# A change to a kernel

A Trainium2 kernel in raw Bass. Each change is traced through the code before it is run; then its result is given, and at the end why.

## The inputs

From the reference program:

~~~python
D_MODEL = 1024
BATCH = 1
SEQ = 1024
DEPTH = 1
MIX_WIDTH = D_MODEL
PLE_DIM = 256
DA_WIDTH = MIX_WIDTH // 2
DA_HEADS = 4
DA_V_DIM = DA_WIDTH // DA_HEADS
DA_HEAD_DIM = DA_V_DIM // 2
ROT_DIM = DA_HEAD_DIM // 4
ROPE_THETA = 500000.0
Q_BLOCK = 128
HG_WIDTH = MIX_WIDTH - DA_WIDTH
HG_HEADS = 4
HG_KEY_DIM = HG_WIDTH // HG_HEADS
HG_VAL_DIM = HG_WIDTH // HG_HEADS
CHUNK = 64
D_FF = 2816
CONV_WIDTH = 3
EPS = 1e-6
IN_SPLIT_SIZES = (
    DA_HEADS * 2 * DA_HEAD_DIM,
    DA_HEADS * 2 * DA_HEAD_DIM,
    DA_HEADS * DA_V_DIM,
    HG_HEADS * HG_KEY_DIM,
    HG_HEADS * HG_KEY_DIM,
    HG_HEADS * HG_KEY_DIM,
    HG_HEADS * HG_VAL_DIM,
    HG_HEADS * HG_VAL_DIM,
)
IN_COLS = sum(IN_SPLIT_SIZES)
IN_SPLIT_POINTS = tuple(int(c) for c in np.cumsum(IN_SPLIT_SIZES)[:-1])
HEAD_DIM = 64
CONV_HEADS = 4
ATTN_HEADS = 8
SGU_HEADS = 4
CONV_W = CONV_HEADS * HEAD_DIM
ATTN_W = ATTN_HEADS * HEAD_DIM
SGU_W = SGU_HEADS * HEAD_DIM
D_MIX = CONV_W + ATTN_W + SGU_W
def setup_inputs(seed=0):
    out = dict(first_inputs(seed))
    for name, value in second_inputs(seed + 1).items():
        if name != "x":
            out[name + "_2"] = value
    return out
def setup_inputs(seed=0):
    import zlib
    import numpy as np
    out = dict(_drawn_inputs(seed))
    spreads = {}
    factors = {'lam_q1': 64.0,
     'hg_lb_gamma': 3.104,
     'ffn_conv_b': 5.149,
     'norm_ple_g': 6.537,
     'q_norm_g_2': 5.144,
     'k_norm_g_2': 7.132,
     'sgu_norm_g_2': 6.376,
     'sgu_b_2': 4.696,
     'norm3_g_2': 36.358}
    for name, (base, spread) in spreads.items():
        noise = np.random.default_rng([zlib.crc32(name.encode()), seed]).standard_normal(out[name].shape)
        drawn = base * np.exp(spread * noise) if base else spread * noise
        out[name] = jnp.asarray(drawn.astype(out[name].dtype))
    for name, factor in factors.items():
        out[name] = (out[name] * factor).astype(out[name].dtype)
    return out
~~~

## The kernel

This version passes the check below. Parts that the changes do not touch are left out, as marked.

~~~python
import itertools
from contextlib import ExitStack
import numpy as np
import concourse.bass as bass
from concourse import mybir
F32 = mybir.dt.float32
F32R = mybir.dt.float32r
I32 = mybir.dt.int32
ALU = mybir.AluOpType
ACT = mybir.ActivationFunctionType
AX_X = mybir.AxisListType.X
P = 128
T = 1024
HALF = 512
KT = 8
# ... lines 16 to 22 left out
HEADS = 4
# ... lines 24 to 30 left out
for _name, _n in (("norm_mix", 8), ("norm_ffn", 8), ("norm_ple", 8), ("final", 8), ("norm1", 8),
                  ("norm2", 8), ("norm3", 8), ("conv_w0", FT), ("conv_w1", FT), ("conv_w2", FT),
                  ("conv_b", FT), ("conv2_w0", 2), ("conv2_w1", 2), ("conv2_w2", 2), ("qn", 1),
                  ("kn", 1), ("sgu_g", 2), ("subln", 1), ("hgn", 1), ("gamma0", 8), ("gamma1", 8),
# ... lines 35 to 40 left out
for _name, _n in (("fin_n1", 8), ("subln", 1), ("qn", 1), ("neg_lam", 1), ("lb", 8), ("omlb", 8),
# ... lines 42 to 45 left out
U_DA = 0
U_HG = U_DA + 3 * HEADS
U_OUT = U_HG + 5 * HEADS
U_OUTH = U_OUT + KT
# ... lines 50 to 58 left out
N_MIX = 0
N_DA = 1
N_HG = N_DA + HEADS
N_FFN = N_HG + HEADS
N_PLE = N_FFN + 1
N_FIN = N_PLE + 1
N_1 = N_FIN + 1
N_QK = N_1 + 1
# ... lines 67 to 72 stand in the diff
H_MIX, H_PLE, H_1, H_3 = range(0, 4 * KT, KT)
E_A22, E_S1, E_S3, E_A11, E_S2, E_A12, E_S4 = range(7)
# ... lines 75 to 83 left out
class Plan:
    def __init__(self, turn, groups, pairs, entry0, full0, pair0, group0, order, late_order, switch):
# ... lines 86 to 100 left out
        self.index = {kind: n for n, kind in enumerate(self.kinds)}
        self.slot = [(order if n < switch else late_order)[n % 4] for n in range(self.entries)]
        self.before = [max([m for m in range(n) if self.slot[m] == self.slot[n]], default=None)
                       for n in range(self.entries)]
# ... lines 105 to 111 left out
    def entry(self, q, i):
        return self.entry0 + self.index["pair", q, i]
    def down_entry(self, g, c):
        return self.entry0 + self.index["down", g, c]
    def emb_entry(self, v, h):
        return self.entry0 + self.index["emb", v, h]
# ... lines 118 to 126 left out
def first_loads(ff, q, g=None, c=None):
    before = 0 if ff is FF1 else FF1.n_pairs + 2 * FF1.groups
    if g is not None:
# ... lines 130 to 149 left out
def da_fill(h):
    return (U_DA + 3 * h + 4, 3) if h + 1 < HEADS else (U_HG + 1, 2)
# ... lines 152 to 156 left out
def da_calm(u):
    h, n = divmod(u - U_DA - 6, 3)
# ... lines 159 to 161 left out
def hg_fill(h):
    return (U_HG + 5 * (h + 1), 3)
# ... lines 164 to 168 left out
def out_fill():
    return [[]] * 5 + filling(U_OUT, KT, 2 * LEVELS - 1, HEADS, 0, 51)
def out_bank(j, hf):
    return 6 + hf if j % 2 and j < 6 else hf
def out_tail():
    return [filling(U_OUT, KT, 1, HEADS, a, b)[0] for a, b in ((51, 55), (55, 60), (60, 64))]
# ... lines 175 to 182 left out
def bass_two_blocks(nc, io):
    ctx = ExitStack()
    with ctx:
        def at(name, cols, off, dt=F32, parts=P):
            shape = [parts, *cols] if isinstance(cols, tuple) else [parts, cols]
            return nc.alloc_sbuf_tensor_at(name, shape, dt, offset=SBUF_BASE + off)
        def sem(name):
            return ctx.enter_context(nc.semaphore(name))
# ... lines 191 to 197 stand in the diff
        mix = at("mix", (KT, T), 128 * KB)
        w_raw = at("w_raw", (2, T), 160 * KB)
# ... lines 200 to 213 left out
        SM_END = VEC_END + (4 * NDER + 31) // 32 * 32
        rows = at("rows", (2, 16), SM_END)
        dsum = at("dsum", (2, 2, KT), SM_END + 128)
        rsm = at("rsm", P, SM_END + 256)
        guard = at("guard", P, SM_END + 256 + 512)
        one = cst[:, 0:1]
        invf = cst[:, 4:5]
# ... lines 221 to 226 stand in the diff
        dq = [at("dq_even", (2, T), S0), at("dq_odd", (2, T), 144 * KB)]
        dqs = [[at(f"dqs{m}_even", T, (152 + 4 * m) * KB, F32R) for m in range(2)],
# ... lines 229 to 329 left out
            return tile[:, r // 2, r % 2 * HALF:(r % 2 + 1) * HALF]
        ps = ctx.enter_context(nc.psum_tensor("ps", [P, 8, HALF], F32))
# ... lines 332 to 337 stand in the diff
        w_in = [sem(f"w_in{s}") for s in range(2)]
        w_hi_done = sem("w_hi_done")
# ... lines 340 to 351 left out
        st_var = sem("st_var")
# ... lines 353 to 358 stand in the diff
        act_step = sem("act_step")
# ... lines 360 to 387 left out
        mix_ready = sem("mix_ready")
# ... lines 389 to 462 left out
        def _(sp_):
            sp_.dma_start(vec[:, :], io["vec"]).then_inc(vec_in, 16)
            for k in range(KT):
                sp_.dma_start(x[:, k, :], io["x"][:, k, :]).then_inc(x_in[k], 16)
                if k < 2:
                    sp_.dma_start(w_raw[:, k, :], io["w_mix"][k]).then_inc(w_in[k], 16)
# ... lines 469 to 473 left out
            def load_mix(u):
                sp_.wait_ge(w_split, u - 1)
                sp_.dma_start(w_raw[:, u % 2, :], io["w_mix"][u]).then_inc(w_in[u % 2], 16)
            for u in range(2, 4):
                load_mix(u)
# ... lines 479 to 487 left out
            def swap_rows(h, i):
                t = 1 - i
                sp_.wait_ge(acc_free, half_no(U_DA + 3 * h + i, 1))
                if i:
                    sp_.wait_ge(qk_ready, 2 * h + 1)
                elif h > 1:
                    sp_.wait_ge(st_sum, N_DA + h - 1)
# ... lines 495 to 499 left out
            def pad_queries(h):
                sp_.wait_ge(qk_high, 4 * h + 4)
                sp_.wait_ge(scored, 2 * KT * h)
# ... lines 503 to 516 stand in the diff
                def load(i, s, u):
                    sp_.wait_ge(w_split, u - 1)
                    sp_.dma_start(w_raw[:, s, 0:cols[s]],
                                  src[bass.ds(2 * i + s + skip, 1), :, 0:cols[s]].rearrange("u p n -> (u p) n")
                                  ).then_inc(w_in[s], 16)
                with sp_.Fori(first, n // 2, 1) as i:
                    for s in range(2):
                        load(i, s, u0 + 2 * i + s)
            def load_quarter(ff, name, q, i):
                n = ff.pair0 + q
                if q == 0 and i % 2 and ff.turn == 0:
                    sp_.wait_ge(w_split, U_OUT)
# ... lines 529 to 540 left out
                else:
                    sp_.wait_ge(e_lo, ff.entry(q - 1, E_A22) + 1)
# ... lines 543 to 549 stand in the diff
                sp_.dma_start(w_raw[:, u % 2, 0:HALF], io["w_out"][k]).then_inc(w_in[u % 2], 16)
                if k == 1:
                    sp_.wait_ge(acc_full, half_no(U_OUT - 1, 1))
                    for j in range(KT):
                        sp_.dma_start(xpart[j][:, :], io["x"][:, KORD[j], :]).then_inc(x_in[j], 16)
                    load_quarter(FF1, "w_gu", 0, 3)
# ... lines 556 to 614 left out
            weights("w_ple", U_PLE, KT, first=1, skip=NE)
            weights("w_mix2", U_SB, U_OUT2 - U_SB)
            weights("w_out2", U_OUT2, KT)
            feed_forward_weights(FF2, "w_f1", "w_f2", "p2", "w_ple2", U_PLE2)
            weights("w_ple2", U_PLE2, KT, first=1, skip=NE)
            sp_.wait_ge(out_done, 16 * KT)
        @block.gpsimd
        def _(pool):
# ... lines 623 to 629 left out
            def split(u0, n, cols=(T, T)):
                def one_unit(u, s, turn, high_there, calm=None):
                    if not high_there:
# ... lines 633 to 636 left out
                        nc.gpsimd.tensor_tensor(w_hi[:, s, 0:cols[s]], w_raw[:, s, 0:cols[s]],
                                                zero.to_broadcast([P, cols[s]]), ALU.add).then_inc(w_hi_done, 1)
# ... lines 639 to 643 left out
                if u0 == 0:
# ... lines 645 to 649 left out
                    for u in range(n, U_OUT):
                        one_unit(u, u % 2, u // 2, u > U_HG + 4, da_calm(u) if u < U_HG + 5 else None)
# ... lines 652 to 729 left out
            split(U_DA, 6)
            split(U_OUT, KT, (HALF, HALF))
# ... lines 732 to 738 left out
        def _(pe):
            mm = nc.tensor.matmul
            def k_step(u, hf, k, s, hi, lo, nk, bank=None, free=None):
                bank = hf if bank is None else bank
                if k == 0 and hf == 0:
                    pe.wait_ge(w_split, u + 1)
                if k == 0 and free is not None:
# ... lines 746 to 756 left out
            def gemm_half(u, hf, s, hi, lo, nk, wait_k=None, first=0, end=None):
                for k in range(first, nk if end is None else end):
# ... lines 759 to 764 left out
            def fill_out(slot):
                for u, hf, k in slot:
                    if u == U_OUT and hf == 0:
                        pe.wait_ge(f_lo, F_MIX + k + 1)
                    j = u - U_OUT
                    if k == 0 and j == 1:
                        pe.wait_ge(mix_ready, 2 * HEADS - 1)
# ... lines 772 to 799 left out
            def head_bcast(n):
                pe.wait_ge(st_inv, n + 1)
# ... lines 802 to 809 left out
                last.then_inc(st_bc, 1)
# ... lines 811 to 825 left out
            def row_bcast(n, bank, src=rsm):
                pe.wait_ge(st_inv, n + 1)
                for c in (0, 4, 1, 5, 2, 6, 3, 7):
                    rows_ = slice(64 * (c // 4), 64 * (c // 4) + 64)
                    last = mm(ps[:, bank + c // 4, (c % 4) * P:(c % 4 + 1) * P],
                              ident[rows_, 16 * c:16 * c + 1].to_broadcast([64, P]), src[rows_, :],
                              start=True, stop=True)
                last.then_inc(st_bc, 1)
# ... lines 834 to 912 left out
            def feed_forward(ff, of, u_last, n_stat, ss_count):
# ... lines 914 to 930 left out
                for q in range(1, ff.n_pairs):
                    for i in range(7):
# ... lines 933 to 935 left out
                        if q == 1 and i == 0:
                            pe.wait_ge(acc_free, half_no(u_last, 1))
                            row_bcast(n_stat, 2)
# ... lines 939 to 955 left out
            row_bcast(N_MIX, 5)
# ... lines 957 to 959 left out
            mm(ps[:, 7, 0:2], one[0:64, :].to_broadcast([64, P]), der[0:64, DER["lamp"]:DER["lamp"] + 2],
# ... lines 961 to 994 left out
            def values_turned(h):
                pe.wait_ge(acc_free, half_no(U_DA + 3 * h + 2, 1))
# ... lines 997 to 1001 left out
            for t in (1, 0):
                pe.wait_ge(acc_free, half_no(U_DA + 1 - t, 1))
# ... lines 1004 to 1007 left out
            gemm_half(U_DA + 2, 1, (U_DA + 2) % 2, a_hi, a_lo, KT)
            for hf in range(2):
                for k in range(KT):
                    k_step(U_DA + 3, hf, k, 1, a_hi, a_lo, KT, hf, half_no(U_DA + 1 + hf, 1))
            values_turned(0)
            for h in range(HEADS):
# ... lines 1014 to 1018 left out
                for qt in range(KT):
                    scores(h, qt, 0)
                    fill(slots[3 * qt])
                    if qt == 0:
# ... lines 1023 to 1026 left out
                        scores(h, 0, 1)
                        if h:
# ... lines 1029 to 1039 stand in the diff
                    fill(slots[3 * qt + 2])
                    weigh(h, qt - 1)
# ... lines 1042 to 1047 left out
            for h in range(HEADS):
                u = U_HG + 5 * h
# ... lines 1050 to 1056 left out
                    da_sums(HEADS - 1)
                gemm_half(u + 3, 1, (u + 3) % 2, a_hi, a_lo, KT)
# ... lines 1059 to 1065 stand in the diff
                              hq[h % 2][:, c * P:(c + 1) * P], start=True, stop=True)
                last.then_inc(lvl_mm, 1)
# ... lines 1068 to 1103 left out
                pe.wait_ge(mix_ready, HEADS + h)
                if h + 1 == HEADS:
                    pe.wait_ge(acc_free, half_no(U_OUT + 5, 1))
# ... lines 1107 to 1122 left out
            row_bcast(N_HG + HEADS - 1, 4)
# ... lines 1124 to 1136 left out
            def embedding(n, q0, h0, u0, turn):
# ... lines 1138 to 1141 left out
                row_bcast(n, 5)
# ... lines 1143 to 1177 left out
            row_bcast(N_1, 5, hsm[:, P:2 * P])
# ... lines 1179 to 1181 left out
            row_bcast(N_FIN, 2, hsm[:, 0:P])
# ... lines 1183 to 1270 left out
            head_bcast(N_SG)
# ... lines 1272 to 1303 left out
        def _(dve):
            tt = nc.vector.tensor_tensor
            ts = nc.vector.tensor_scalar
            stt = nc.vector.scalar_tensor_tensor
            steps = [0]
            def step(ins):
                ins.then_inc(dve_step, 1)
                steps[0] += 1
                dve.wait_ge(dve_step, steps[0])
            def col(name, j=0, n=1):
                return vec[:, bass.ds(VEC[name] + j, n)]
            def dcol(name, j=0, n=1):
                return der[:, bass.ds(DER[name] + j, n)]
# ... lines 1317 to 1321 left out
            def leave_half(u, hf, dst, bank=None):
                dve.wait_ge(acc_full, half_no(u, hf))
                tt(dst[:, hf * HALF:(hf + 1) * HALF], ps[:, hf if bank is None else bank, :], rstd[:, hf * HALF:(hf + 1) * HALF],
# ... lines 1325 to 1328 left out
            def prep(q, k, gain, xk, h):
                dve.wait_ge(h_hi, h + k + 1)
                stt(a_lo[:, k, :], xk, gain, a_hi[:, k, :].bitcast(F32), ALU.mult,
# ... lines 1332 to 1336 left out
            def head_inverse(n):
# ... lines 1338 to 1340 left out
                nc.vector.reciprocal(hsm[:, :], hsm[:, :]).then_inc(st_inv, 1)
            def row_inverse(n, scale):
                dve.wait_ge(st_sum, n + 1)
                ts(rsm[:, :], ps[:, 7, 0:P], scale, EPS, ALU.mult, ALU.add).then_inc(st_var, 1)
                dve.wait_ge(st_root, n + 1)
                nc.vector.reciprocal(rsm[:, :], rsm[:, :]).then_inc(st_inv, 1)
            def da_guard(h):
                if h:
                    dve.wait_ge(st_sum, N_DA + h)
                sums = dsum[:, h % 2, 0, :].rearrange("p (c o) -> p c o", o=1).to_broadcast([P, KT, 16])
                stt(guard[:, :].rearrange("p (c r) -> p c r", c=KT), sums, P * EPS, sums, ALU.mult,
                    ALU.mult).then_inc(guarded, 1)
            def da_inverse(h):
                dve.wait_ge(st_sum, N_DA + h + 1)
                ts(rsm[:, :], ps[:, 7, 0:P], 1.0 / P, None, ALU.mult).then_inc(st_var, 1)
            def da_root(h):
                dve.wait_ge(st_root, N_DA + h + 1)
                nc.vector.reciprocal(rsm[:, :], rsm[:, :]).then_inc(st_inv, 1)
            def table(n, off):
# ... lines 1360 to 1363 left out
                step(stt(dst, w, -TURN[0], a, ALU.mult, ALU.add))
                for part in TURN[1:]:
                    step(stt(dst, w, -part, dst, ALU.mult, ALU.add))
# ... lines 1367 to 1373 left out
            def products():
                step(tt(dcol("fin_n1", 0, 8), col("final", 0, 8), col("norm1", 0, 8), ALU.mult))
                step(ts(dcol("subln"), col("subln"), 1.0 - LAMBDA_INIT, None, ALU.mult))
                step(ts(dcol("qn"), col("qn"), 0.125, None, ALU.mult))
                step(tt(dcol("lamp"), col("lam", 0), col("lam", 1), ALU.mult))
                tt(dcol("lamp", 1), col("lam", 2), col("lam", 3), ALU.mult).then_inc(lam_ready, 1)
                step(tt(dcol("lb", 0, 8), col("gamma0", 0, 8), col("gamma1", 0, 8), ALU.max))
                step(tt(dcol("g0", 0, 8), col("gamma0", 0, 8), dcol("lb", 0, 8), ALU.subtract))
                tt(dcol("g1", 0, 8), col("gamma1", 0, 8), dcol("lb", 0, 8), ALU.subtract).then_inc(g_ready, 1)
            def bounds():
                dve.wait_ge(lam_exp, 1)
                step(tt(dcol("g1", 0, 8), dcol("g0", 0, 8), dcol("g1", 0, 8), ALU.add))
                step(nc.vector.reciprocal(dcol("g1", 0, 8), dcol("g1", 0, 8)))
                step(tt(dcol("lb", 0, 8), dcol("g0", 0, 8), dcol("g1", 0, 8), ALU.mult))
                step(ts(dcol("omlb", 0, 8), dcol("lb", 0, 8), -1.0, 1.0, ALU.mult, ALU.add))
                step(stt(dcol("neg_lam"), dcol("lame", 1), LAMBDA_INIT, dcol("lame", 0), ALU.subtract,
# ... lines 1390 to 1397 left out
            for k in range(KT):
                dve.wait_ge(x_in[k], 16)
                dve.wait_ge(h_hi, k + 1)
                stt(a_lo[:, k, :], x[:, k, :], col("norm_mix", k), a_hi[:, k, :].bitcast(F32), ALU.mult,
# ... lines 1402 to 1407 left out
            row_inverse(N_MIX, 1.0 / T)
# ... lines 1409 to 1411 left out
            leave(U_DA, dq[0][:, 1, :])
            leave(U_DA + 1, dq[0][:, 0, :], 0, 2)
            bounds()
            leave_half(U_DA + 2, 0, dv[:, :], 4)
            dve.wait_ge(cs_in, 128)
            def row_max(h, qt, m):
                g = KT * h + qt
                dve.wait_ge(scored, 2 * g + m + 1)
                step(nc.vector.reduce_max(rows[:, m, 0:1], banks(2 + 2 * m), AX_X))
# ... lines 1421 to 1423 left out
            def combine(h, qt):
# ... lines 1425 to 1428 left out
                step(stt(rows[:, r, 6:7], rows[:, r, 5:6], dcol("neg_lam"), dsum[:, h % 2, 0, qt:qt + 1],
                         ALU.mult, ALU.mult))
                stt(de0[:, r, :], de1[:, :], rows[:, r, 6:7], de0[:, r, :], ALU.mult,
                    ALU.add).then_inc(w_ready, 1)
            def rotate_first(t):
                dve.wait_ge(swapped, 2 - t)
                qk = dq[0][:, t, :]
                step(tt(ang[:, :], banks((2, 6)[t]), sinm[:, :], ALU.mult))
# ... lines 1437 to 1449 left out
            def low(h, t, m):
                dve.wait_ge(qk_high, 4 * h + 2 * (1 - t) + m + 1)
                r, o = slice(64 * m, 64 * m + 64), slice(64 * (1 - m), 64 * (1 - m) + 64)
                hi = (dkk if t else dqs)[h % 2][m][r, :].bitcast(F32)
# ... lines 1454 to 1462 stand in the diff
            leave_half(U_DA + 2, 1, dv[:, :])
# ... lines 1464 to 1466 left out
            leave(U_DA + 3, dq[1][:, 1, :])
            for h in range(HEADS):
# ... lines 1469 to 1474 left out
                for qt in range(KT):
                    if qt:
                        combine(h, qt - 1)
# ... lines 1478 to 1485 stand in the diff
                    if qt:
# ... lines 1487 to 1505 left out
                evict(sum(slots[3 * KT - 3:3 * KT], []), u_next, next_)
# ... lines 1507 to 1516 stand in the diff
                dve.wait_ge(f_hi, F_MIX + k + 1)
                tt(lo, mix[:, k, :], hi.bitcast(F32), ALU.subtract).then_inc(f_lo, 1)
            def add_part(slot):
                for u, hf in finished(slot, HEADS):
                    k, c = u - U_OUT, slice(hf * HALF, (hf + 1) * HALF)
# ... lines 1522 to 1524 left out
            for h in range(HEADS):
                u = U_HG + 5 * h
# ... lines 1527 to 1542 left out
                for d in range(2):
                    j = HEADS * d + h
                    dve.wait_ge(sig_done, 4 * h + 2 * d + 2)
                    step(ts(hf_[:, d, :], hf_[:, d, :], dcol("omlb", j), dcol("lb", j), ALU.mult, ALU.add))
                    step(ts(hk[:, d, :], hk[:, d, :], dcol("omlb", j), None, ALU.mult))
# ... lines 1548 to 1555 left out
                    da_root(HEADS - 1)
                else:
# ... lines 1558 to 1566 stand in the diff
                tt(chunks(hatt[:, :], P), banks(4).rearrange("p (n t) -> p n t", t=P),
                   ident[:, :].rearrange("p (o t) -> p o t", o=1).to_broadcast([P, KT, P]),
# ... lines 1569 to 1581 left out
                def put(l, g):
                    i = 15 * h + 1 + 2 * l + g
                    dve.wait_ge(att_put, i - 1 if l or g else i)
                    mask = hmask[:, l, :].rearrange("p (o t) -> p o t", o=1).to_broadcast([P, 4, P])
# ... lines 1586 to 1607 left out
                for d in range(2):
# ... lines 1609 to 1613 left out
                    for a, c in zip(order[:-1], order[1:]):
# ... lines 1615 to 1618 left out
                        else:
                            ins = stt(dst, hk[:, d, a * P:(a + 1) * P],
# ... lines 1621 to 1630 left out
            row_inverse(N_HG + HEADS - 1, 1.0 / P)
            add_part(tail[1])
            hg_norm(HEADS - 1, 4)
            add_part(tail[2])
            mix_low(KT - 1, mg_lo[3][:, :], mg_hi[3][:, :])
            def rest(k):
                dve.wait_ge(f_hi, F_MIX2 + k + 1)
                tt(b_lo[:, k, :], mix[:, k, :], b_hi[:, k, :].bitcast(F32), ALU.subtract).then_inc(f_lo, 1)
            def add_to_x(u, k, old=None, bank=0):
                for hf in range(2):
                    c = slice(hf * HALF, (hf + 1) * HALF)
                    dve.wait_ge(acc_full, half_no(u, hf))
                    tt(x[:, k, c], ps[:, bank + hf, :], x[:, k, c] if old is None else old[:, c],
                       ALU.add).then_inc(acc_free, 1)
            def staged(of, jj, gain):
                k, k4 = jj, jj + KPAIR
                gk, g4 = col(gain, k), col(gain, k4)
# ... lines 1648 to 1650 left out
                step(stt(t1, a[:, 0:HALF], gk, t3, ALU.mult, ALU.subtract))
                step(stt(t2, b[:, HALF:T], g4, t1, ALU.mult, ALU.add))
                step(stt(t3, b[:, HALF:T], g4, t3, ALU.mult, ALU.subtract))
                stt(t4, b[:, 0:HALF], g4, t2, ALU.mult, ALU.subtract).then_inc(t_stage, 1)
            def lows(of, which, jj, gain):
# ... lines 1656 to 1658 left out
                stt(of.first[jj][1][:, :], x[:, k, 0:HALF], col(gain, k), of.first[jj][0][:, :].bitcast(F32),
# ... lines 1660 to 1665 left out
            def lower_low(of, which, jj, gain):
                k4 = jj + KPAIR
                dve.wait_ge(t_hi, 3 * (KPAIR * which + jj) + 2)
                stt(of.lower[jj][1][:, :], x[:, k4, :], col(gain, k4), of.lower[jj][0][:, :].bitcast(F32),
# ... lines 1670 to 1678 left out
            def out_projection(u0, turn, of, gain):
                def scaled(k):
                    dve.wait_ge(x_in[k], 16 * turn)
                    step(stt(x[:, k, :], x[:, k, :], col("final", k), rstd[:, :], ALU.mult, ALU.mult))
# ... lines 1683 to 1712 left out
            def last_down(ff, h, gain):
                g = ff.groups - 1
                def low(k):
                    dve.wait_ge(h_hi, h + k + 1)
                    stt(a_lo[:, k, :], x[:, k, :], col(gain, k), a_hi[:, k, :].bitcast(F32), ALU.mult,
# ... lines 1718 to 1754 left out
            for n in range(KT):
                k = KORD[n]
                dve.wait_ge(acc_free, half_no(U_OUT + n, 1))
# ... lines 1758 to 1769 left out
            def gated_tile(q):
# ... lines 1771 to 1790 left out
                step(ts(conv[:, :], pad[:, 0:T], col("conv_w0", q), col("conv_b", q), ALU.mult, ALU.add))
                some(2)
                step(stt(conv[:, :], gate, col("conv_w1", q), conv[:, :], ALU.mult, ALU.add))
                some(2)
                stt(conv[:, :], pad[:, 2:T + 2], col("conv_w2", q), conv[:, :], ALU.mult,
# ... lines 1796 to 1807 left out
            def final_low(k):
                dve.wait_ge(h_hi, H_1 + k + 1)
                stt(a_lo[:, k, :], x[:, k, :], dcol("fin_n1", k), a_hi[:, k, :].bitcast(F32), ALU.mult,
# ... lines 1811 to 1846 left out
            dve.wait_ge(st_sum, N_1 + 1)
            fin, both = hsm[:, 0:P], hsm[:, P:2 * P]
            ts(fin, ps[:, 7, 0:P], 1.0 / T, EPS, ALU.mult, ALU.add).then_inc(st_var, 1)
            dve.wait_ge(st_root, N_FIN + 1)
            nc.vector.reciprocal(fin, fin).then_inc(st_inv, 1)
            dve.wait_ge(st_inv, N_FIN + 1)
            step(stt(both, ps[:, 7, P:2 * P], 1.0 / T, fin, ALU.mult, ALU.mult))
            step(tt(both, both, fin, ALU.mult))
            ts(both, both, EPS, None, ALU.add).then_inc(st_var, 1)
            dve.wait_ge(st_root, N_1 + 1)
            step(nc.vector.reciprocal(both, both))
            tt(both, both, fin, ALU.mult).then_inc(st_inv, 1)
# ... lines 1859 to 1873 left out
            def weights(p, n, hh):
                _, _, w, masked = SEGS[n]
                s = NSEG * p + n
                a = sa[:, 2 * (s % 2) + hh, 0:w]
                dve.wait_ge(sa_done, 2 * s + hh + 1)
                if masked:
                    step(tt(a[:, w - P:w], a[:, w - P:w], ctri[:, :], ALU.mult))
                dve.wait_ge(scanned, 2 * s + hh + 1)
                if s >= 2:
                    dve.wait_ge(sw_tr, 2 * (s - 2) + hh + 1)
                top = T if masked else T - SEGS[n - 1][2]
                tt(sw[:, 2 * (s % 2) + hh, 0:w], a, srem[:, hh, top - w + 1:top + 1],
                   ALU.mult).then_inc(sw_ready, 1)
            step(nc.vector.memset(srem[:, :, T:T + 1], 1.0))
            dve.wait_ge(tri_in, 32)
            for p in range(HEADS):
                u = U_SB + 3 * p
# ... lines 1891 to 1897 stand in the diff
                leave_half(u + 2, 1, sv[:, :])
# ... lines 1899 to 1905 left out
                for n in range(NSEG + 1):
                    if n < NSEG:
                        remains(p, n, 0)
                        remains(p, n, 1)
                        weights(p, n, 0)
                        weights(p, n, 1)
                    evict(slots[2 * n] + slots[2 * n + 1], u_next, next_)
            def short_conv(j):
                dve.wait_ge(acc_free, half_no((U_CV1 if j else U_CV) + 2, 1))
                step(tt(cp[:, 2:T + 2], cc[:, 0, :], cc[:, 1, :], ALU.mult))
                step(ts(cc[:, 0, :], cp[:, 0:T], col("conv2_w0", j), None, ALU.mult))
                step(stt(cc[:, 0, :], cp[:, 1:T + 1], col("conv2_w1", j), cc[:, 0, :], ALU.mult, ALU.add))
                step(stt(cc[:, 0, :], cp[:, 2:T + 2], col("conv2_w2", j), cc[:, 0, :], ALU.mult, ALU.add))
                tt(mix[:, j, :], cc[:, 0, :], cc[:, 2, :], ALU.mult).then_inc(mix_ready, 1)
                dve.wait_ge(mix_ready, 2 * HEADS + j + 1)
            def gate_bias(j):
                dve.wait_ge(gs_mm, j + 1)
                for hh in range(2):
                    r = slice(64 * hh, 64 * hh + 64)
                    tt(chunks(mix[r, 6 + j, :], P), banks(4 + 2 * hh)[r, :].rearrange("p (n t) -> p n t", t=P),
                       gb[r, j, :].rearrange("p (o t) -> p o t", o=1).to_broadcast([64, KT, P]),
                       ALU.add).then_inc(g_done, 1)
            def gate(j):
                dve.wait_ge(g_done, 2 * j + 2)
                dve.wait_ge(gelu_done, j + 3)
                tt(mix[:, 6 + j, :], mix[:, 6 + j, :], gu[:, j, :], ALU.mult).then_inc(mix_ready, 1)
# ... lines 1932 to 1937 left out
            head_inverse(N_SG)
            leave_half(U_CV1 + 1, 0, cc[:, 1, :])
# ... lines 1940 to 1946 stand in the diff
            leave_half(U_CV1 + 1, 1, cc[:, 1, :])
# ... lines 1948 to 1963 left out
            def squared_tiles(q):
# ... lines 1965 to 1972 left out
                stt(pad[:, 0:T], pad[:, 0:T], 0.0, rstd[:, :], ALU.max, ALU.mult).then_inc(hid_ready, 1)
                some(2 * KT)
                dve.wait_ge(f_full, FF2.done(q, E_A12))
                stt(uv[:, 0, :], ps[:, bk[E_A12], :], 0.0, rstd[:, 0:HALF], ALU.max, ALU.mult).then_inc(f_read, 1)
# ... lines 1977 to 1979 left out
                stt(uv[:, 1, :], uv[:, 1, :], 0.0, rstd[:, HALF:T], ALU.max, ALU.mult).then_inc(hid_ready, 1)
# ... lines 1981 to 1988 left out
        def _(act):
# ... lines 1990 to 1992 left out
            def step(ins):
                ins.then_inc(act_step, 1)
                steps[0] += 1
                act.wait_ge(act_step, steps[0])
# ... lines 1997 to 1999 left out
            def col(name, j=0, n=1):
                return vec[:, VEC[name] + j:VEC[name] + j + n]
            def dcol(name, j=0, n=1):
                return der[:, DER[name] + j:DER[name] + j + n]
# ... lines 2004 to 2010 left out
                av(hsm[:, :], hsm[:, :], ACT.Sqrt).then_inc(st_root, 1)
# ... lines 2012 to 2019 stand in the diff
                step(av(dcol("g0", 0, 8), dcol("g0", 0, 8), ACT.Exp))
                step(av(dcol("g1", 0, 8), dcol("g1", 0, 8), ACT.Exp))
                act.wait_ge(lam_mm, 1)
                av(dcol("lame", 0, 2), ps[:, 7, 0:2], ACT.Exp).then_inc(lam_exp, 1)
# ... lines 2024 to 2029 left out
            def first_high(k):
                act.wait_ge(x_in[k], 16)
                av(a_hi[:, k, :], x[:, k, :], ACT.Copy, scale=col("norm_mix", k)).then_inc(h_hi, 1)
# ... lines 2033 to 2046 left out
                first_square(k - 1)
# ... lines 2048 to 2054 stand in the diff
                g = KT * h + qt
                act.wait_ge(max_ready, 2 * g + m + 1)
# ... lines 2057 to 2060 left out
                av(de1[:, :] if m else de0[:, g % 2, :], banks(2 + 2 * m), ACT.Exp, scale=0.125,
# ... lines 2062 to 2070 left out
            def output_half(h, hf):
                act.wait_ge(o_mm, KT * h + 4 * hf + 4)
                av(mix[:, h, hf * HALF:(hf + 1) * HALF], ps[:, 7, :], ACT.Copy).then_inc(o_out, 1)
# ... lines 2074 to 2082 left out
            def value_rows(h):
# ... lines 2084 to 2086 left out
                av(dvt[:, :, :], banks(4).rearrange("p (c e) -> p c e", c=KT), ACT.Copy).then_inc(v_ready, 1)
# ... lines 2088 to 2095 left out
            for h in range(HEADS):
                value_rows(h)
                for qt in range(KT):
# ... lines 2099 to 2102 left out
                    if qt == 0 and h:
                        row_sqrt(N_DA + h - 1)
# ... lines 2105 to 2114 left out
                if h:
                    act.wait_ge(st_sum, N_DA + h)
                av(ang[:, :], mix[:, h, :], ACT.Square).then_inc(o_sq, 1)
            act.dma_start(hmask[:, :, :], io["hmask"]).then_inc(hmask_in, 16)
            def mix_high(k, hi):
                act.wait_ge(mix_ready, k + 1)
                act.wait_ge(acc_full, half_no(U_OUT - 1, 1))
                av(hi, mix[:, k, :], ACT.Copy).then_inc(f_hi, 1)
# ... lines 2123 to 2126 left out
            for h in range(HEADS):
                u = U_HG + 5 * h
# ... lines 2129 to 2133 left out
                row_sqrt(N_HG + h - 1)
                act.wait_ge(v_tr, HEADS + h + 1)
                av(hvt[:, :, :], banks(2).rearrange("p (c e) -> p c e", c=KT), ACT.Copy).then_inc(v_ready, 1)
# ... lines 2137 to 2154 left out
                for d in range(2):
# ... lines 2156 to 2158 left out
                    av(hkd[:, :, :], banks(2).rearrange("p (c e) -> p c e", c=KT),
# ... lines 2160 to 2165 left out
                av(mix[:, HEADS + h, :], banks(6), ACT.Copy).then_inc(ho_out, 1)
                act.wait_ge(ho_out, h + 1)
                av(hkd_flat, mix[:, HEADS + h, :], ACT.Square).then_inc(o_sq, 1)
            row_sqrt(N_HG + HEADS - 1)
            def rounded(first, last, m):
                act.wait_ge(mix_ready, m)
                for k in range(first, last):
                    av(b_hi[:, k, :], mix[:, k, :], ACT.Copy).then_inc(f_hi, 1)
# ... lines 2174 to 2177 left out
            def prep_due(ff, q, gain, k):
                act.wait_ge(x_add, 2 * KT * (ff.group0 + ff.groups - 1) + 2 * k + 2)
                av(a_hi[:, k, :], x[:, k, :], ACT.Copy, scale=col(gain, k)).then_inc(h_hi, 1)
# ... lines 2181 to 2195 left out
            def highs(of, jj, gain):
                av(of.first[jj][0][:, :], x[:, jj, 0:HALF], ACT.Copy, scale=col(gain, jj)).then_inc(t_hi, 1)
                av(of.lower[jj][0][:, :], x[:, jj + KPAIR, :], ACT.Copy, scale=col(gain, jj + KPAIR)).then_inc(t_hi, 1)
# ... lines 2199 to 2213 left out
            def entry_high(ff, e):
                if e >= ff.entry0 + ff.entries:
                    return
                kind, q, i = ff.kinds[e - ff.entry0]
                before = ff.before[e - ff.entry0]
                if before is not None:
# ... lines 2220 to 2227 left out
                if kind == "emb":
                    act.wait_ge(quarter_in[2 + i], 16 * ff.emb_loads(q))
                    src = quarter[2 + i]
                elif kind == "down" and i % 2:
                    act.wait_ge(quarter_in[0], 16 * first_loads(ff, None, q, i))
                    src = quarter[0]
                elif kind == "down":
# ... lines 2235 to 2275 left out
            def feed_forward(ff, first_part, second_part, n_stat):
                for q in range(ff.n_pairs):
                    for i in range(7):
                        if i == PRE and ff.begins(q):
# ... lines 2280 to 2286 stand in the diff
                            second_part(q - 1)
                        if i == (E_S2 if q else E_S1):
# ... lines 2289 to 2295 left out
                        if q == 0 and i == E_S4:
                            row_sqrt(n_stat)
# ... lines 2298 to 2348 left out
            def final_high(k):
                if k < KT - 1:
                    act.wait_ge(a_free, k + 1)
# ... lines 2352 to 2358 stand in the diff
                        act.wait_ge(acc_free, half_no(u0 + k, hf))
                        av(pad_a[:, 0, c], pad_a[:, 0, c], ACT.Sigmoid).then_inc(pg_sig, 1)
# ... lines 2361 to 2368 left out
                    else:
# ... lines 2370 to 2374 left out
                        av(to[:, 1, :], x[:, k, :], ACT.Square, scale=col("final", k)).then_inc(sq_ready, 1)
                        act.dma_start(x_back[:, k, :], x[:, k, :]).then_inc(x_out, 16)
                        if k == KT - 2:
                            for j in range(3, KT - 2):
                                final_high(j)
# ... lines 2380 to 2386 stand in the diff
                w = SEGS[n][2]
# ... lines 2388 to 2406 left out
            def out_rows(p, n):
                j, _, _, masked = SEGS[n]
                if j % 4 == 3 and (j < 4 or not masked):
                    act.wait_ge(so_mm, 2 * (NSEG * p + n) + 2)
                    c = slice(j // 4 * HALF, (j // 4 + 1) * HALF)
                    av(mix[:, 2 + p, c], ps[:, 7, :], ACT.Copy).then_inc(so_out, 1)
# ... lines 2413 to 2416 left out
            for p in range(HEADS):
# ... lines 2418 to 2424 stand in the diff
                for n in range(NSEG + 2):
# ... lines 2426 to 2428 left out
                    if n == 0:
                        act.wait_ge(sv_tr, p + 1)
                        av(svt[:, :, :], banks(6).rearrange("p (c e) -> p c e", c=KT),
# ... lines 2432 to 2449 left out
            for j in range(2):
# ... lines 2451 to 2453 left out
                act.wait_ge(st_sum, N_SG)
                av((c_buf, ss)[j][:, :], gv[:, j, :], ACT.Square).then_inc(g_sq, 1)
            head_sqrt(N_SG)
            for j in range(2):
                act.wait_ge(g_tr, j + 1)
                av(gvt[:, j, :, :], banks(6 - 4 * j).rearrange("p (c e) -> p c e", c=KT),
# ... lines 2460 to 2533 left out
def kernel(**inputs):
# ... lines 2535 to 2537 left out
    def tiles(w, order=None):
        kt, nt = w.shape[0] // P, w.shape[1] // P
        w = w.reshape(kt, P, nt, P).transpose(2, 1, 0, 3).reshape(nt, P, kt * P)
        return w if order is None else w[order]
# ... lines 2542 to 2550 left out
    vecs = {
# ... lines 2552 to 2556 left out
        "sgu_g": cols(v["sgu_norm_g_2"], 2), "subln": cols(v["da_subln_g"], 1),
        "hgn": cols(v["hg_norm_g"], 1), "gamma0": cols(v["hg_lb_gamma"][:, 0], 8),
# ... lines 2559 to 2570 left out
    arrays["w_mix"] = tiles(v["w_in"][0], order)
# ... lines 2572 to 2595 left out
    io = {k: nc.dram_tensor(f"in_{k}", a.shape, mybir.dt.from_np(a.dtype), kind="ExternalInput").ap()
          for k, a in arrays.items()}
    io["out"] = nc.dram_tensor("out_x", (P, KT, T), F32, kind="ExternalOutput").ap()
# ... lines 2599 to 2602 left out
~~~

## The check

Each version is built for the chip and then run in the instruction-level simulator with its race detector on. The run must end, and the outputs must be finite and agree with the reference within bounds. A version can fail by a data race, a semaphore race, a deadlock, NaN or inf, wrong values, a read of memory that it has not written, or a refusal by the build. The simulator fills memory that was never written with NaN and refuses most reads of bytes that still belong to an earlier tile. The race detector takes semaphore waits and drains, with what follows from them, as order. Queue order serves between TensorE's matmuls and transposes, except in the row-tile case below; on another engine it does not order a compute instruction's write after an earlier compute instruction's read, whatever the distance. It also counts as data races, when nothing orders them, two engines on one PSUM bank and 32-partition quadrant, reads included; two matmuls from different row tiles of one tiling mode into one bank and quadrant; and two Pool instructions in which different Q7 cores both read or both write the same 16 partitions, the cores being counted from each operand's start partition. A wait on an engine's compute instruction covers its earlier compute instructions. Most reads of SBUF or PSUM bytes last written under another tensor's name are refused, padding included.

## Change 1, to the kernel above

~~~diff
--- before.py
+++ after.py
@@ -67,6 +67,9 @@
 N_SG = N_QK + HEADS
 N_2 = N_SG + 1
 N_3 = N_2 + 1
+SPREAD = tuple(range(N_DA, N_HG + HEADS - 1))
+def bc_no(n):
+    return n + 1 - len([m for m in SPREAD if m <= n])
 F_MIX = 0
 F_MIX2 = F_MIX + KT
 Q_MIX, Q_FFN, Q_PLE, Q_1, Q_2, Q_3 = range(0, 6 * KT, KT)
@@ -191,7 +194,6 @@
         KB = 1024
         a_hi = at("a_hi", (KT, T), 0, F32R)
         a_lo = at("a_lo", (KT, T), 32 * KB, F32R)
-        mtest = at("mtest", 3*T, -15 * KB)
         b_hi = at("b_hi", (KT, T), 64 * KB, F32R)
         b_lo = at("b_lo", (KT, T), 96 * KB, F32R)
         x = at("x", (KT, T), 128 * KB)
@@ -221,6 +223,7 @@
         lower_rows, upper_rows = cst[:, 72:104], cst[:, 56:88]
         heads = (cst[:, 24:56], cst[:, 8:40])
         S0 = 64 * KB
+        spread = at("spread", T, -15 * KB)
         xpart = [at(f"part{k}", T, (16 + 4 * k if k < 4 else 32 + 4 * k) * KB) for k in range(KT)]
         mg_hi = [at(f"mg_hi{k}", T, S0 + o * KB, F32R) for k, o in enumerate((0, 8, 36, 52))]
         mg_lo = [at(f"mg_lo{k}", T, S0 + o * KB, F32R) for k, o in enumerate((4, 32, 48, 24))]
@@ -332,6 +335,7 @@
         def banks(a, n=2):
             return ps[:, a:a + n, :].rearrange("p a b -> p (a b)")
         x_back = nc.dram_tensor("x_back", (P, KT, T), F32, kind="Internal").ap()
+        factors = nc.dram_tensor("factors", (len(SPREAD), KT, P), F32, kind="Internal").ap()
         rope = nc.dram_tensor("rope", (3, 8, T), F32, kind="Internal").ap()
         vec_in = sem("vec_in")
         param_in = sem("param_in")
@@ -353,6 +357,8 @@
         st_root = sem("st_root")
         st_inv = sem("st_inv")
         st_bc = sem("st_bc")
+        fac_out = sem("fac_out")
+        fac_in = sem("fac_in")
         guarded = sem("guarded")
         rstd_ready = sem("rstd_ready")
         dve_step = sem("dve_step")
@@ -503,14 +509,26 @@
                 for m in range(2):
                     r = slice(64 * m, 64 * m + 64)
                     sp_.dma_start(dqz[m][r, :].bitcast(F32), dqs[h % 2][m][r, :].bitcast(F32)).then_inc(z_in, 16)
+            def spread_factors(n):
+                i = SPREAD.index(n)
+                sp_.wait_ge(st_inv, n + 1)
+                sp_.dma_start(factors[i], rsm[0:P:16, :]).then_inc(fac_out, 16)
+                sp_.wait_ge(fac_out, 16 * (i + 1))
+                sp_.wait_ge(mix_ready, i)
+                sp_.dma_start(spread[:, :], factors[i].rearrange("(o c) t -> o (c t)", o=1).to_broadcast([P, T])
+                              ).then_inc(fac_in, 16)
             for u in range(4, 7):
                 load_mix(u)
             for h in range(1, HEADS):
                 swap_rows(h, 0)
+                if h > 1:
+                    spread_factors(N_DA + h - 2)
                 load_mix(U_DA + 3 * h + 4)
                 swap_rows(h, 1)
                 load_mix(U_DA + 3 * h + 5)
                 pad_queries(h)
+                if h + 1 == HEADS:
+                    spread_factors(N_DA + h - 1)
                 load_mix(U_DA + 3 * h + 6)
             def weights(name, u0, n, cols=(T, T), first=0, skip=0):
                 src = io[name]
@@ -543,7 +561,10 @@
                     sp_.wait_ge(s_ready, 4 * (n - 1) + 1)
                 sp_.dma_start(quarter[i], io[name][2 * q + i // 2, :, i % 2 * HALF:(i % 2 + 1) * HALF]
                               ).then_inc(quarter_in[i], 16)
-            weights("w_mix", U_DA, U_OUT, first=(3 * HEADS + 4) // 2)
+            for u in range(U_HG + 4, U_OUT):
+                if u > U_HG + 5 and (u - U_HG) % 5 == 1:
+                    spread_factors(N_HG + (u - U_HG) // 5 - 2)
+                load_mix(u)
             for k in range(2 * KT):
                 u = U_OUT + k
                 sp_.wait_ge(w_split, u - 1)
@@ -1029,11 +1050,7 @@
                             da_sums(h - 1)
                         fill(slots[2])
                         continue
-                    if qt == 1 and h:
-                        row_bcast(N_DA + h - 1, 6)
                     scores(h, qt, 1)
-                    if qt == 1 and h:
-                        pe.wait_ge(mix_ready, h)
                     turn_weights(h, qt - 1, 0)
                     fill(slots[3 * qt + 1])
                     turn_weights(h, qt - 1, 1)
@@ -1059,7 +1076,6 @@
                 gemm_half(u + 4, 0, (u + 4) % 2, a_hi, a_lo, KT)
                 pe.wait_ge(acc_free, half_no(u + 3, 1))
                 transposes(hv, 2, v_tr)
-                row_bcast(N_HG + h - 1, 6)
                 pe.wait_ge(ksum_ready, h + 1)
                 for c in range(KT):
                     last = mm(ps[:, 4 + c // 4, (c % 4) * P:(c % 4 + 1) * P], hatt[:, c * P:(c + 1) * P],
@@ -1454,9 +1470,9 @@
                 ins = tt(dkl[h % 2][r, :] if t else dqs[h % 2][m][o, :], dq[h % 2][r, t, :], hi, ALU.subtract)
                 if m:
                     ins.then_inc(qk_low, 1)
-            def da_norm(h, bank):
-                dve.wait_ge(st_bc, N_DA + h + 1)
-                stt(mix[:, h, :], mix[:, h, :], dcol("subln"), banks(bank), ALU.mult,
+            def da_norm(h):
+                dve.wait_ge(fac_in, 16 * (h + 1))
+                stt(mix[:, h, :], mix[:, h, :], dcol("subln"), spread[:, :], ALU.mult,
                     ALU.mult).then_inc(mix_ready, 1)
             rotate_first(1)
             rotate_first(0)
@@ -1478,8 +1494,8 @@
                     if qt == 1 and h:
                         da_root(h - 1)
                     row_max(h, qt, 0)
-                    if qt == 1 and h:
-                        da_norm(h - 1, 6)
+                    if qt == 2 and h:
+                        da_norm(h - 1)
                     row_max(h, qt, 1)
                     if qt == 0 and h:
                         da_inverse(h - 1)
@@ -1507,10 +1523,13 @@
                 evict(sum(slots[3 * KT:], []), u_next, next_)
             def chunks(buf, size):
                 return buf.rearrange("p (n t) -> p n t", t=size)
-            def hg_norm(h, bank):
-                dve.wait_ge(st_bc, N_HG + h + 1)
-                step(stt(mix[:, HEADS + h, :], mix[:, HEADS + h, :], col("hgn"), banks(bank), ALU.mult,
-                         ALU.mult))
+            def hg_norm(h, bank=None):
+                if bank is None:
+                    dve.wait_ge(fac_in, 16 * (HEADS + h + 1))
+                else:
+                    dve.wait_ge(st_bc, bc_no(N_HG + h))
+                step(stt(mix[:, HEADS + h, :], mix[:, HEADS + h, :], col("hgn"),
+                         spread[:, :] if bank is None else banks(bank), ALU.mult, ALU.mult))
                 dve.wait_ge(silu_done, h + 1)
                 tt(mix[:, HEADS + h, :], mix[:, HEADS + h, :], hg[:, :], ALU.mult).then_inc(mix_ready, 1)
             def mix_low(k, lo, hi):
@@ -1558,9 +1577,9 @@
                     row_inverse(N_HG + h - 1, 1.0 / P)
                 leave_half(u + 3, 1, hv[:, :])
                 if h == 0:
-                    da_norm(HEADS - 1, 6)
+                    da_norm(HEADS - 1)
                 else:
-                    hg_norm(h - 1, 6)
+                    hg_norm(h - 1)
                     dve.wait_ge(mix_ready, HEADS + h)
                 leave_half(u + 4, 0, hg[:, :])
                 dve.wait_ge(lvl_mm, 15 * h + 1)
@@ -1891,7 +1910,7 @@
                 n = N_QK + p
                 leave_half(u + 2, 0, sv[:, :], None if p else 4)
                 head_inverse(n)
-                dve.wait_ge(st_bc, n + 1)
+                dve.wait_ge(st_bc, bc_no(n))
                 for t, gain in enumerate((dcol("qn"), col("kn"))):
                     stt(sk[p % 2][:, t, :], sk[p % 2][:, t, :], gain, banks(4 - 2 * t), ALU.mult,
                         ALU.mult).then_inc(qk2_ready, 1)
@@ -1940,7 +1959,7 @@
             dve.wait_ge(gate_in, 48)
             tt(gw[:, :, :], gw[:, :, :], gmask[:, :].rearrange("p (o t) -> p o t", o=1)
                .to_broadcast([P, 4, P]), ALU.mult).then_inc(gw_ready, 1)
-            dve.wait_ge(st_bc, N_SG + 1)
+            dve.wait_ge(st_bc, bc_no(N_SG))
             for j in range(2):
                 stt(gv[:, j, :], gv[:, j, :], col("sgu_g", j), banks(4 - 2 * j), ALU.mult,
                     ALU.mult).then_inc(gn_ready, 1)
@@ -2012,8 +2031,8 @@
             def row_sqrt(n, src=rsm[:, :]):
                 act.wait_ge(st_var, n + 1)
                 av(src, src, ACT.Sqrt).then_inc(st_root, 1)
-            def keep_rstd(bc, bank=5):
-                act.wait_ge(st_bc, bc)
+            def keep_rstd(n, bank=5):
+                act.wait_ge(st_bc, bc_no(n))
                 av(rstd[:, :], banks(bank), ACT.Copy).then_inc(rstd_ready, 1)
             def gammas():
                 act.wait_ge(g_ready, 1)
@@ -2048,7 +2067,7 @@
             first_square(KT - 1)
             turns(0)
             row_sqrt(N_MIX)
-            keep_rstd(N_MIX + 1)
+            keep_rstd(N_MIX)
             turns(1)
             gammas()
             def exps(h, qt, m):
@@ -2280,7 +2299,7 @@
                             for c in range(4):
                                 entry_high(ff, ff.down_entry(q // ff.pairs - 1, c) + 4)
                         if q == 1 and i == E_A22:
-                            keep_rstd(n_stat + 1, 2)
+                            keep_rstd(n_stat, 2)
                         if q and i == ff.first_due:
                             first_part(q - 1)
                         if q and i == ff.second_due:
@@ -2352,7 +2371,7 @@
                 av(a_hi[:, k, :], x[:, k, :], ACT.Copy, scale=dcol("fin_n1", k)).then_inc(h_hi, 1)
             def embedding(u0, turn, n):
                 row_sqrt(n)
-                keep_rstd(n + 1)
+                keep_rstd(n)
                 for k in range(KT):
                     for hf in range(2):
                         c = slice(hf * HALF, (hf + 1) * HALF)
@@ -2380,7 +2399,7 @@
             embedding(U_PLE, 0, N_PLE)
             row_sqrt(N_FIN, hsm[:, 0:P])
             row_sqrt(N_1, hsm[:, P:2 * P])
-            keep_rstd(N_FIN + 1)
+            keep_rstd(N_FIN)
             act.dma_start(past[:, :], io["past"]).then_inc(tri_in, 16)
             act.dma_start(ctri[:, :], io["ctri"]).then_inc(tri_in, 16)
             def betas(p, n, hh, rest):
@@ -2418,7 +2437,7 @@
                 if p == 0:
                     square(0, 0)
                     square(0, 1)
-                    act.wait_ge(st_bc, N_1 + 1)
+                    act.wait_ge(st_bc, bc_no(N_1))
                     av(rstd_f[:, :], banks(2), ACT.Copy).then_inc(xf_ready, 1)
                 head_sqrt(N_QK + p)
                 act.wait_ge(x_out, 16 * KT)
~~~

### Trace

1. Hunks in order.
- Constants: `SPREAD = range(N_DA, N_HG + HEADS - 1)` and `bc_no(n)`, a new numbering for `st_bc`.
- SBUF: `mtest` (12 KiB at -15 KB) is dropped.
- SBUF: `spread` (T fp32, 4 KiB) is placed at -15 KB.
- DRAM: `factors` (len(SPREAD), 8, 128).
- Semaphores: `fac_out`, `fac_in`.
- Sync queue: new `spread_factors(n)`, which goes rsm rows -> DRAM -> `spread`. It is called in the DA loop at h=2, h=3 and again at h=3.
- Sync queue: `weights("w_mix", ...)` becomes a Python loop over u from U_HG+4 to U_OUT-1, with calls at certain u.
- PE: `row_bcast` into banks 6-7 and the `mix_ready` wait go from the DA loop; `row_bcast` goes from the HG loop.
- DVE: `da_norm` reads `spread` after `fac_in`, at qt==2. `hg_norm` does the same unless a bank is given.
- Three DVE waits (one of them in `hg_norm`, with a bank), `keep_rstd` and one ACT wait use `bc_no`.

2. Numbers. HEADS=4, so N_DA=1, N_HG=5, and SPREAD = range(1, 8) = 1..7, seven entries. U_DA=0, U_HG=12, U_OUT=12+20=32.

3. `bc_no`. N_MIX gives 1. N_HG+3=8 gives 8+1-7=2. That is the broadcast kept on PE, `row_bcast(N_HG + HEADS - 1, 4)`, the second increment of `st_bc`. N_FFN=9 gives 3. The removed broadcasts are n=1..3 (qt==1 of heads 1 to 3) and n=4..7 (HG heads 0 to 3), seven in all, so the numbering agrees.

4. Values. `row_bcast` put row 16c of rsm into columns c*128..c*128+127. `rsm[0:P:16, :]` takes rows 0,16,...,112 into `factors[i]` (8,128), and `(c t)` flattens them in that order. The broadcast DMA gives every partition the same 1024 values. These are DMAs between SBUF and DRAM, fp32 to fp32 from the sync engine, with no cast. The partition step is in dim 0. The destination names each element once and the repeated side is the source. Both are legal.

5. Is the second DMA ordered after the first? It reads DRAM that the first one wrote. `sp_.wait_ge(fac_out, 16 * (i + 1))` stands between them. The Trainium skill (DMA: Bandwidth & Descriptors) says only the full increment shows the data landed, and the same issuer waits for it. Only one such DMA is in flight per semaphore. Ordered.

6. Could `spread` be overwritten while a norm reads it? Load i waits `mix_ready` >= i. Each norm adds one, on its reading `stt` or on a `tt` that follows a `step` wait. Load 3 waits for three norms and load 4 for `da_norm(3)`. Closed by `sp_.wait_ge(mix_ready, i)`.

7. Could rsm be rewritten while the DMA reads it? `da_inverse(h)` in head h+1 comes after `da_norm(h-1)` in head h, which waited `fac_in` 16*h, itself issued after `fac_out`. In HG, `row_inverse(N_HG + h - 1)` follows the previous norm's `fac_in` wait. Ordered.

8. Bank 7 after the removed PE waits. `da_inverse(h-1)` reads `ps[:, 7, 0:P]` at qt 0 on DVE, and `weigh(h, 0)` comes at qt 1. The removed `row_bcast` carried a `st_inv` wait. `combine(h, 0)` increments `w_ready` at qt 1, after the DVE read. The wait on it, inside `turn_weights` or `weigh`, is left out. The HG counterpart depends on where PE next writes bank 7, also left out. These stay unproved, with no failure shown.

9. Does the sync queue stall early in the DA loop? In iteration h=2 the call is `spread_factors(1)`. Ahead of it are `load_mix(7)`, `swap_rows(1,1)`, `load_mix(8)`, `pad_queries(1)` (scored >= 16, all of head 0), `load_mix(9)` (w_split >= 8) and `swap_rows(2,0)` (st_sum >= 2). The call needs `st_inv` >= 2, from `da_root(0)` at head 1, qt 1. DVE asks for `fac_in` 16 at head 1, qt 2, later than all of these as far as the printed lines show; the body of `da_calm` is left out. At h=3, `spread_factors(2)` serves head 2 in the same way, and `spread_factors(3)` after `pad_queries(3)` serves head 3. That makes three loads, i=0,1,2.

10. The HG loads. The loop runs u=16..31 with test `u > 17 and (u - 12) % 5 == 1`.
- u=18: 6//5=1, n = 5+1-2 = 4 (head 3 of DA), i=3.
- u=23: 11//5=2, n=5, i=4.
- u=28: 16//5=3, n=6, i=5.
- The next would be u=33, and the range ends at 31.
So these are three calls, and six in total. Entry n=7 (i=6, HG head 2) gets none here.

11. Might n=7 be sent elsewhere? `spread_factors` is a name that this diff adds, so every call to it stands on an added line. The added lines hold exactly three call sites, two in the DA loop and one in the HG loop. The following `for k in range(2 * KT)` loop gets no added line. Left-out lines are unchanged and cannot call it or raise `fac_in`. The final value of `fac_in` is 6*16=96.

12. Who waits for more? On DVE in the HG loop: h=0 `da_norm(3)` waits 64; h=1 `hg_norm(0)` waits 16*5=80; h=2 `hg_norm(1)` waits 96; h=3 `hg_norm(2)`, called with no bank, waits 16*(4+2+1)=112. 112 is never reached. DVE stops in HG head 3, before `leave_half(u + 4, 0, ...)` of unit 31. PE then stops too: its `mix_ready` >= HEADS+3 = 7 needs that same norm, since DA gave 4 and `hg_norm(0)`, `hg_norm(1)` gave 2, six in all. The stall holds on every schedule.

13. Do the HG spreads before that pass? At u=18 the call waits `st_inv` >= 5, from `da_root(3)` in HG head 0. Loads 15 to 17 precede it and need splits up to unit 15 only. At u=23, load 22 needs unit 20 split, and unit 20 is multiplied in head 1 itself. No earlier stall appears in the printed lines.

14. Ranking. The missing seventh spread is certain and leaves DVE waiting for 112 against 96. The bank-7 orders of step 8 are merely possible. The expected first failure is a hang in the last HG head.

Verdict before the run: it deadlocks (chance of passing: 2 in 100).

### Result

The version deadlocked.

~~~text
DeadlockException: Deadlock detected!
simulate(): machine quiescent with 43 timeline(s) still parked — deadlock:
  core 0 I-1336: parked on SemWait { wait: SyncWait { sync_type: semaphore, id: 106, ant_name: Some("acc_full"), wait_mode: sem_ge_reg, wait_value: None, wait_reg: Some("Pool_tmp_1333") }, receive_overhead_ns: 35 }
  core 0 I-19205: parked on SemWait { wait: SyncWait { sync_type: semaphore, id: 129, ant_name: Some("fac_in"), wait_mode: sem_ge_imm, wait_value: Some(112), wait_reg: None }, receive_overhead_ns: 7 }
  core 0 I-23537: parked on SemWait { wait: SyncWait { sync_type: semaphore, id: 167, ant_name: Some("k_decayed"), wait_mode: sem_ge_imm, wait_value: Some(43), wait_reg: None }, receive_overhead_ns: 8 }
  core 0 I-436: parked on SemWait { wait: SyncWait { sync_type: semaphore, id: 105, ant_name: Some("w_split"), wait_mode: sem_ge_imm, wait_value: Some(35), wait_reg: None }, receive_overhead_ns: 0 }
  core 0 I-6546: parked on SemWait { wait: SyncWait { sync_type: semaphore, id: 171, ant_name: Some("att_put"), wait_mode: sem_ge_imm, wait_value: Some(46), wait_reg: None }, receive_overhead_ns: 29 }
[cut]
~~~

## Trying a fix

Step 12 found it: the `fac_in` timeline parked at 112 is DVE in `hg_norm(2)`, while six spreads give 96. The seventh, `spread_factors(7)`, must be issued before sync turns to the `U_OUT` loads; the other four parked waits printed likely follow, and the list is cut.

~~~diff
--- before.py
+++ after.py
@@ -566,4 +566,5 @@
                     spread_factors(N_HG + (u - U_HG) // 5 - 2)
                 load_mix(u)
+            spread_factors(N_HG + HEADS - 2)
             for k in range(2 * KT):
                 u = U_OUT + k
~~~

The added call has i = 6 and raises `fac_in` to 112. It needs `st_inv` 8, from `row_inverse(7)` in head 3, and `mix_ready` 6, already given by then. All units through 31 are loaded before it, so no cycle shows. It delays the load of unit 32, likely first used in the last head's fills. The bank 7 orders of step 8 remain the chief risk, though later DVE increments seem to cover them. Chance of passing: 82 in 100.

The patched version passed the check.

The run confirms that the seventh spread was all that was missing for the check; the patched version was not run on a chip. It cures the fault and keeps the whole change. It gives up issuing the load of unit 32 ahead of that spread. "must be issued before sync turns to the `U_OUT` loads" is too strong: early in the `for k in range(2 * KT)` loop would likely serve too, as far as the printed lines show.

## Why change 1 failed

The deciding rule is the code's arithmetic: a wait above the sum of all increments is never met, whatever the schedule. Before the change, each of the seven norms in `SPREAD` had its own `row_bcast` on PE, issued in a loop over heads, and waited for it on `st_bc`, so none of them could fall outside a range of load indices. A chip would hang too: the Trainium skill's page on debugging hangs lists unsatisfiable semaphore waits among the usual causes (not run).

The trace in hindsight. The forecast before the first run was right, and steps 10 to 12 decided it. Step 12 also names PE's `mix_ready` wait for 7; the printed part of the message shows no wait on that semaphore, so PE may be held at an earlier wait. Step 8 left the order around bank 7 open because it rests on left-out lines; the patched version has the same removed broadcasts and waits and passes the simulator, which settles the doubt for the checker but not for the chip. Step 9 also leaned on the left-out body of `da_calm`; the reported stall is in the last HG head, and the patched version passes with that order unchanged.

To carry over. When a per-head transfer is issued from a loop with another index, here the load loop with its modulo test, list the indices that fire within the range and compare the total increments with the largest wait; here the turn of n = 7 (HG head 2's factors, read in the last head) fell at u = 33, past `U_OUT`.
